# A change to a kernel

A Trainium2 kernel in raw Bass. Each change is traced through the code before it is run; then its result is given, and at the end why.

## The inputs

From the reference program:

~~~python
D_MODEL = 1024
BATCH = 1
SEQ = 256
DEPTH = 2
HEAD_DIM = 64
N_HEADS = D_MODEL // HEAD_DIM
H_DSA = N_HEADS // 2
H_FOX = N_HEADS - H_DSA
D_LATENT = D_MODEL // 8
H_IDX = 8
D_IDX = 64
TOPK_MAX = 256
Q_BLOCK = 128
D_FF = ((8 * D_MODEL // 3 + 127) // 128) * 128
N_BUCKETS = 32
MAX_DISTANCE = 128
EPS = 1e-6
NEG = -1e30
kernel_name = 'hybrid_dsa_fox_macaron'
_drawn_inputs = setup_inputs
def setup_inputs(seed: int = 0) -> dict:
    key = jax.random.key(seed)
    ks = jax.random.split(key, 20)
    in_width = H_DSA * HEAD_DIM + D_LATENT + H_IDX * D_IDX + D_IDX + H_IDX + 3 * H_FOX * HEAD_DIM + H_FOX
    f32 = jnp.float32
    def nrm(k, shape, fan_in):
        return jax.random.normal(k, shape, f32) * (fan_in ** -0.5)
    def gain(k, shape):
        return 1.0 + 0.05 * jax.random.normal(k, shape, f32)
    return {
        'x': jax.random.normal(ks[0], (BATCH, SEQ, D_MODEL), f32),
        'ffn1_norm': gain(ks[1], (DEPTH, D_MODEL)),
        'ffn1_gate': nrm(ks[2], (DEPTH, D_MODEL, D_FF), D_MODEL),
        'ffn1_up': nrm(ks[3], (DEPTH, D_MODEL, D_FF), D_MODEL),
        'ffn1_down': nrm(ks[4], (DEPTH, D_FF, D_MODEL), D_FF),
        'mix_norm': gain(ks[5], (DEPTH, D_MODEL)),
        'w_in': nrm(ks[6], (DEPTH, D_MODEL, in_width), D_MODEL),
        'b_forget': 2.0 + 3.0 * jax.random.uniform(ks[7], (DEPTH, H_FOX), f32),
        'ckv_norm': gain(ks[8], (DEPTH, D_LATENT)),
        'w_uk': nrm(ks[9], (DEPTH, D_LATENT, H_DSA, HEAD_DIM), D_LATENT),
        'w_uv': nrm(ks[10], (DEPTH, D_LATENT, H_DSA, HEAD_DIM), D_LATENT),
        'w_out': nrm(ks[11], (DEPTH, D_MODEL, D_MODEL), D_MODEL),
        'ffn2_norm': gain(ks[12], (DEPTH, D_MODEL)),
        'ffn2_gate': nrm(ks[13], (DEPTH, D_MODEL, D_FF), D_MODEL),
        'ffn2_up': nrm(ks[14], (DEPTH, D_MODEL, D_FF), D_MODEL),
        'ffn2_down': nrm(ks[15], (DEPTH, D_FF, D_MODEL), D_FF),
        'rel_bias': 0.5 * jax.random.normal(ks[16], (N_BUCKETS, H_DSA), f32),
        'final_norm': gain(ks[17], (D_MODEL,)),
    }
def setup_inputs(seed=0):
    import zlib
    import numpy as np
    out = dict(_drawn_inputs(seed))
    spreads = {}
    factors = {}
    for name, (base, spread) in spreads.items():
        noise = np.random.default_rng([zlib.crc32(name.encode()), seed]).standard_normal(out[name].shape)
        drawn = base * np.exp(spread * noise) if base else spread * noise
        out[name] = __import__('jax').numpy.asarray(drawn.astype(out[name].dtype))
    for name, factor in factors.items():
        out[name] = (out[name] * factor).astype(out[name].dtype)
    return out
~~~

## The kernel

This version passes the check below. Parts that the changes do not touch are left out, as marked.

~~~python
from contextlib import ExitStack
import numpy as np
import concourse.bass as bass
from concourse import mybir
F32 = mybir.dt.float32
F32R = mybir.dt.float32r
BF16 = mybir.dt.bfloat16
ALU = mybir.AluOpType
ACT = mybir.ActivationFunctionType
P = 128
D = 1024
S = 256
S3 = 3 * P
DEPTH = 2
NB = S // P
KT = D // P
HD = 64
NH = 8
# ... lines 19 to 21 left out
NBUCKET = 32
# ... lines 23 to 27 left out
SCALE = HD ** -0.5
W_SCALE = NH ** -0.5
UNIT = 1024
FRONT = 2 * UNIT
CHUNK = 3 * UNIT
MIXC = 12
LC = 2 * NF + MIXC
# ... lines 35 to 41 stand in the diff
NEXT = [(MIX_USED[0], MIX_USED[1][0]), ((FRONT, UNIT), FRONT)] * (DEPTH - 1) + [(MIX_USED[0], MIX_USED[1][0]), ((0, 0), 0)]
KI, QI, KA, QA, FX = 0, 1, 5, 9, 13
NFEAT = 21
NQI = KA - QI
NTILE = 1 + NFEAT - QA
# ... lines 47 to 59 stand in the diff
            return ctx.enter_context(nc.sbuf_tensor(name, shape, dt))
        def sems(names):
            return [ctx.enter_context(nc.semaphore(n)) for n in names.split()]
# ... lines 63 to 67 left out
        xhi, xlo = xboth[:, :, 0:S], xboth[:, :, S:2 * S]
        ones = sb("ones", [P, P])
        diag = sb("diag", [P, NB, P])
# ... lines 71 to 78 stand in the diff
        mhalf = sb("mhalf", [P, NB])
        gains_all = sb("gains_all", [P, DEPTH, NG])
        fgain = sb("fgain", [P, D])
# ... lines 82 to 86 left out
        cst = sb("cst", [P, NC])
        nident = sb("nident", [P, P], BF16)
        bias = sb("bias", [P, NH, S])
        feat = sb("feat", [P, NFEAT, S])
        xn = feat[:, NFEAT - 9:NFEAT - 1, :].rearrange("p a t -> p (a t)").rearrange("p (b d) -> p b d", b=NB)
# ... lines 92 to 98 stand in the diff
        mz = sb("mz", [P, NB, NH])
        ez = sb("ez", [P, NB, NH])
        lz = sb("lz", [P, NB, NH])
# ... lines 102 to 105 left out
        chi = sb("chi", [P, S], F32R)
        clo = sb("clo", [P, S], F32R)
        score = sb("score", [P, S3])
        top8 = sb("top8", [P, NB, 8])
        drop = sb("drop", [P, S3], BF16)
        lg = sb("lg", [P, 4, S3])
# ... lines 112 to 115 left out
        pr = sb("pr", [P, 4, S3])
        relu = pr
        prT = sb("prT", [P, 2, S3])
# ... lines 119 to 123 left out
        warm = sb("warm", [P, NB])
        spare = sb("spare", [P, 2 * NB])
        ident = cst[:, C_ID:C_ID + P]
# ... lines 127 to 135 stand in the diff
        ps = ctx.enter_context(nc.psum_tensor("ps", [P, 8, 512], F32))
        GU = 4
        ROWS_FFN, ROWS_MIX = 2, 7
        CB = 2
        KIB = 0
        TABB = 3
        WARMB = 6
        WFB = 3
        SUM, CUMQ = 1, S
        LOGB, TURNB, PVB, FILLB, VALB = 6, 5, 4, 2, 0
        NPAIR = NH
        front_in, back_in = sems("front_in0 front_in1"), sems("back_in0 back_in1")
        lead_in, x_in = sems("lead_in0 lead_in1"), sems("x_in0 x_in1")
        lead_hi, id_in = sems("lead_hi id_in")
        table_in, const_in, rb_in, gain_in, fgain_in = sems("table_in const_in rb_in gain_in fgain_in")
        table_out, bias_in, out_done = sems("table_out bias_in out_done")
        half_set, nident_set, rb_set, tab_mm, tab_sb = sems(
            "half_set nident_set rb_set tab_mm tab_sb")
        hi_front, hi_back = sems("hi_front hi_back")
        w_front, w_back = sems("w_front w_back")
# ... lines 156 to 167 stand in the diff
        wft_out, wf_mm, cn_out, chi_out, clo_out = sems("wft_out wf_mm cn_out chi_out clo_out")
        idx_mm, relu_out, score_out, top_step, drop_out = sems("idx_mm relu_out score_out top_step drop_out")
        va_mm, va_out, vf_mm, vf_out = sems("va_mm va_out vf_mm vf_out")
        qk_mm, lg_out, mt_out, nm_out, pr_out = sems("qk_mm lg_out mt_out nm_out pr_out")
        tr_mm, prT_out, pv_mm = sems("tr_mm prT_out pv_mm")
        rinv_out, prn_out, othi_out, otlo_out = sems("rinv_out prn_out othi_out otlo_out")
        (fin_out,) = sems("fin_out")
# ... lines 175 to 182 left out
        def _(sp):
            sp.dma_start(X[:, 0, :], x[:, 0, :]).then_inc(x_in[0], 16)
            sp.dma_start(X[:, 1, :], x[:, 1, :]).then_inc(x_in[1], 16)
            for g in range(2):
                sp.dma_start(raw[:, 0, g * UNIT:(g + 1) * UNIT], stream[0, :, g * UNIT:(g + 1) * UNIT]).then_inc(lead_in[g], 16)
            def load_front(s, i):
                sp.dma_start(raw[:, s, 0:FRONT], stream[bass.ds(i * 2 + s, 1), :, 0:FRONT].rearrange(
                    "a p n -> (a p) n")).then_inc(front_in[s], 16)
            def load_back(s, i):
                sp.dma_start(raw[:, s, FRONT:CHUNK], stream[bass.ds(i * 2 + s, 1), :, FRONT:CHUNK].rearrange(
                    "a p n -> (a p) n")).then_inc(back_in[s], 16)
            def reload(i):
                for s in range(2):
                    sp.wait_ge(w_front, (i * 2 + s - 1) * 2)
                    load_front(s, i)
                    sp.wait_ge(w_back, i * 2 + s - 1)
                    load_back(s, i)
            load_front(1, 0)
            load_back(0, 0)
# ... lines 202 to 219 stand in the diff
                    at = slice(j * 512, (j + 1) * 512)
                    sp.wait_ge(fin_out, 2 * b + j + 1)
                    sp.dma_start(out[b, :, at], xn[:, b, at]).then_inc(out_done, 16)
            sp.wait_ge(out_done, 16 * NB * 2)
        @block.gpsimd
        def _(pool):
# ... lines 226 to 233 left out
            def share(l, hh):
                n, s = l * 2 * NH + hh + 1, hh % 4
                pool.wait_ge(pr_out, n)
                nc.gpsimd.tensor_tensor(rinv[:, :, hh], rsum[:, :, hh], mone[:, :], ALU.pow).then_inc(rinv_out, 1)
                pool.wait_ge(rinv_out, n)
                for b, at, m in ((0, slice(0, P), P), (1, slice(P, S3), S)):
                    t = nc.gpsimd.tensor_tensor(pr[:, s, at], pr[:, s, at], rinv[:, b, hh:hh + 1].to_broadcast([P, m]),
                                                ALU.mult)
                t.then_inc(prn_out, 1)
            pool.wait_ge(rb_in, 16)
            pool.wait_ge(table_in, 16)
            nc.gpsimd.tensor_copy(rbhi, rb).then_inc(rb_set, 1)
            nc.gpsimd.tensor_copy(onehot_r, onehot).then_inc(rb_set, 1)
            pool.wait_ge(rb_set, 2)
            nc.gpsimd.tensor_tensor(rblo, rb, rbhi.bitcast(F32), ALU.subtract).then_inc(rb_set, 1)
# ... lines 249 to 259 stand in the diff
            power(DEPTH * 3)
        @block.scalar
        def _(act):
            def split_front(l, k, i=0, used=FRONT):
                act.wait_ge(front_in[k % 2], front_arrivals(l, k, i))
                for at in (slice(0, used // 2), slice(used // 2, used)):
                    nc.scalar.copy(whi[:, k % 2, at], raw[:, k % 2, at]).then_inc(hi_front, 1)
            def split_back(l, k, i=0, used=UNIT):
# ... lines 268 to 274 left out
            def norm(n, g, l, first=False):
                squares(n, 0)
                for k in range(KT):
                    if k % 2 == 0:
                        act.wait_ge(xt_mm, n * (KT // 2) + (k // 2 + 1))
                    nc.scalar.mul(xhi[:, k, :], ps[:, 4 + k // 2, S * (k % 2):S * (k % 2) + S],
                                  gains_all[:, l, g + k:g + k + 1]).then_inc(xhi_out, 1)
                if first:
                    act.wait_ge(lead_in[1], 16)
                    nc.scalar.copy(whi[:, 0, UNIT:FRONT], raw[:, 0, UNIT:FRONT]).then_inc(hi_front, 2)
# ... lines 285 to 287 left out
            def ffn(l, phase):
                k0 = phase * (NF + MIXC)
                def step(f, i=0, back=UNIT, front=FRONT):
                    s, n = f % 2, l * (2 * NF) + i * 2 + (phase * NF + f)
# ... lines 292 to 306 left out
                    if front:
                        act.wait_ge(front_done, n + 1)
                        split_front(l, k0 + f + 2, i, front)
# ... lines 310 to 320 stand in the diff
            def mix(l):
                def front(m):
                    split_front(l, NF + m, used=MIX_USED[m][0] if m < MIXC else FRONT)
                def back(m):
                    split_back(l, NF + m, used=MIX_USED[m][1] if m < MIXC else UNIT)
                def probs(hh):
                    act.wait_ge(nm_out, l * 2 * NH + hh + 1)
                    t = hh % 4
                    if hh >= 4:
                        act.wait_ge(tr_mm, l * 2 * NH + hh - 3)
                    nc.scalar.activation(pr[:, t, 0:P], lg[:, t, 0:P], ACT.Exp, bias=nm[:, t, 0:1],
                                         scale=SCALE, accum_out=rsum[:, 0, hh:hh + 1])
                    nc.scalar.activation(pr[:, t, P:S3], lg[:, t, P:S3], ACT.Exp, bias=nm[:, t, 1:2],
                                         scale=SCALE, accum_out=rsum[:, 1, hh:hh + 1]).then_inc(pr_out, 1)
                def out_high(p):
                    act.wait_ge(pv_mm, l * NPAIR + p + 1)
                    nc.scalar.copy(ohi[:, p, :], ps[:, PVB, 0:S]).then_inc(othi_out, 1)
# ... lines 338 to 343 stand in the diff
                query_out(QI)
                act.wait_ge(az_out, l + 1)
                nc.scalar.activation(ez[:], az[:], ACT.Exp, scale=-1.0).then_inc(ez_out, 1)
                act.wait_ge(ez_out, l + 1)
                nc.scalar.activation(lz[:], ez[:], ACT.Ln, bias=1.0).then_inc(lz_out, 1)
                act.wait_ge(c_mm, l + 1)
                front(2)
                act.wait_ge(feat_mm, l * NFEAT + (KI + 1))
# ... lines 352 to 360 stand in the diff
                front(3)
                query_out(QI + 3)
                def relu_head(h):
# ... lines 364 to 366 left out
                    nc.scalar.activation(relu[:, h % 4, :], ps[:, (6, 2)[h // 2 % 2] + h % 2, 0:S3], ACT.Relu,
                                         scale=SCALE * W_SCALE).then_inc(relu_out, 1)
# ... lines 369 to 375 left out
                relu_head(2)
                relu_head(3)
                key_out(KA + 2)
# ... lines 379 to 384 stand in the diff
                back(3)
                front(4)
                act.wait_ge(feat_mm, l * NFEAT + (QA + 1))
# ... lines 388 to 396 left out
                for p in range(NPAIR + 2):
# ... lines 398 to 414 left out
                    if p == 4:
                        act.wait_ge(vf_mm, l * 2 * 4 + 2 * 4)
                        for b in range(NB):
                            nc.scalar.mul(val[:, b, D // 2:D], ps[:, VALB + b, :], rstd[:, b:b + 1]).then_inc(vf_out, 1)
# ... lines 419 to 428 left out
                    if p == 8:
                        act.wait_ge(wo_mm, l * 2 * KT + 10)
                        front(12)
                        act.wait_ge(wo_mm, l * 2 * KT + 12)
# ... lines 433 to 441 stand in the diff
            act.wait_ge(gain_in, 16)
            for l in range(DEPTH):
                norm(l * 3, G_FFN1, l, first=l == 0)
# ... lines 445 to 454 left out
        def _(pe):
# ... lines 456 to 473 left out
            def lead(n):
                for g in range(2):
# ... lines 476 to 479 left out
                    for k in range(KT):
                        if g == 0:
                            pe.wait_ge(xhi_out, n + k + 1)
                        nc.tensor.matmul(ps[:, g, 0:S], whi[:, 0, g * UNIT + k * P:g * UNIT + (k + 1) * P], xhi[:, k, :],
                                         start=k == 0, stop=False)
                    pe.wait_ge(w_front, g + 1)
                    for k in range(KT):
                        nc.tensor.matmul(ps[:, g, 0:S], wlo[:, 0, g * UNIT + k * P:g * UNIT + (k + 1) * P], xhi[:, k, :],
                                         start=False, stop=False)
                for k in range(KT):
                    pe.wait_ge(xlo_out, n + k + 1)
                    last = [nc.tensor.matmul(ps[:, g, 0:S], whi[:, 0, g * UNIT + k * P:g * UNIT + (k + 1) * P], xlo[:, k, :],
                                             start=False, stop=k == KT - 1) for g in range(2)]
                return last
            def relative_bias():
                pe.wait_ge(rb_set, 3)
                nc.tensor.matmul(ps[0:NH, TABB, 0:TAB], rbhi, onehot_r, start=True, stop=False)
                nc.tensor.matmul(ps[0:NH, TABB, 0:TAB], rblo, onehot_r, start=False, stop=True).then_inc(tab_mm, 1)
            def w(s, at, n):
                return whi[:, s, at:at + n], wlo[:, s, at:at + n]
            def xt(k, b=None):
                at = slice(0, S) if b is None else slice(b * P, (b + 1) * P)
# ... lines 502 to 522 left out
            def ffn(l, phase):
                k0 = phase * (NF + MIXC)
                def up(f, i=0):
                    s, n = f % 2, l * (2 * NF) + i * 2 + (phase * NF + f)
                    if f == 0:
                        if (l, phase) == (0, 0):
# ... lines 529 to 534 left out
                        gate, up = first([(ps[:, g, 0:S], lambda k, g=g: w(0, g * UNIT + k * P, P)) for g in range(2)],
                                         l * (3 * KT) + 2 * phase * KT)
# ... lines 537 to 539 left out
                    for g in range(2):
                        if f >= 3:
                            if g == 0:
                                pe.wait_ge(gsum_out, l * (2 * NF - 2) + i * 2 + (phase * (NF - 1) + f - 2))
                            else:
                                pe.wait_ge(usum_out, l * (2 * NF - 4) + i * 2 + (phase * (NF - 2) + f - 2))
                        front_here(l, k0 + f, i, g)
                        for k in range(KT):
                            if f == 1 and g == 0 and k == KT // 2:
                                spread_rows(l * 3 + 2 * phase, ROWS_FFN)
                            if f == NF - 1 and g == 1:
                                t = three(ps[:, GU + 2 * s + 1, 0:S], w(s, UNIT + k * P, P), xt(k), k == 0, k == KT - 1)
                            else:
                                t = wide(GU + 2 * s + g, w(s, g * UNIT + k * P, P), k)
                        t.then_inc((gate_mm, front_done)[g], 1)
                def down(f, i=0):
                    s, n = f % 2, l * (2 * NF) + i * 2 + (phase * NF + f)
# ... lines 557 to 567 left out
                if (l, phase) == (0, 0):
                    pe.wait_ge(tab_sb, 1)
                down(0)
                with pe.Fori(0, NF // 2 - 2) as i:
# ... lines 572 to 580 left out
            def mix(l):
# ... lines 582 to 604 left out
                def project(k, b, s, at):
                    a = ohi[:, k, b * P:(b + 1) * P], olo[:, k, b * P:(b + 1) * P]
                    for j in range(2):
                        t = three(ps[:, 2 * b + j, :], a, w(s, at + j * 512, 512), k == 0, k == KT - 1)
                        if (k, b, j) == (KT - 1, 1, 0):
                            t.then_inc(acc_mm, 1)
                    t.then_inc(wo_mm, 1)
                def logits(p):
                    g, h2 = divmod(p, NH // 2)
                    q, key = (QA + h2, KA + h2) if g == 0 else (FX + 2 * h2, FX + 2 * h2 + 1)
                    if p:
                        pe.wait_ge(lg_out, l * 2 * NH + 2 * p)
                    if g:
                        pe.wait_ge(feat_out, l * NTILE + (7 + 2 * h2))
# ... lines 619 to 634 stand in the diff
                        pe.wait_ge(prT_out, l * 2 * NH + hh)
                    for j in range(3):
                        t = nc.tensor.transpose(ps[:, TURNB, j * P:(j + 1) * P], pr[:, hh % 4, j * P:(j + 1) * P], ident)
                    t.then_inc(tr_mm, 1)
                def attend(p):
# ... lines 640 to 644 left out
                    for i in range(2):
                        v = slice((2 * p + i) * HD, (2 * p + i + 1) * HD)
                        nc.tensor.matmul(ps[i * HD:(i + 1) * HD, PVB, 0:S], val[:, 0, v], prT[:, i, 0:S],
                                         start=True, stop=False)
                    for i in range(2):
                        v = slice((2 * p + i) * HD, (2 * p + i + 1) * HD)
                        t = nc.tensor.matmul(ps[i * HD:(i + 1) * HD, PVB, P:S], val[:, 1, v], prT[:, i, S:S3],
                                             start=False, stop=True)
                    t.then_inc(pv_mm, 1)
                def token_major():
                    pe.wait_ge(wft_out, l + 1)
                    for b in range(NB):
                        t = nc.tensor.matmul(ps[:, WFB, b * 2 * NH:(b + 1) * 2 * NH], wft[:, b * P:(b + 1) * P],
# ... lines 658 to 668 left out
                t, u = first([(ps[:, CB, 0:S], lambda k: w(0, k * P, P)),
                              (ps[0:KW, KIB, 0:S], lambda k: w(0, KT * P + k * KW, KW))], l * (3 * KT) + KT)
# ... lines 671 to 673 left out
                tile(QI + 1, front(1), UNIT, token_major)
                tile(QI + 2, back(1), FRONT, latent_rows)
                pe.wait_ge(logf_out, l + 1)
                for b in range(NB):
                    nc.tensor.matmul(ps[0:NH, SUM, 0:S], logf[:, b, :], tri[:, b, :], start=b == 0, stop=b == 1)
                for b in range(NB):
                    for r in range(b + 1):
                        t = nc.tensor.matmul(ps[:, SUM, CUMQ + b * NH:CUMQ + (b + 1) * NH], tri[:, r, b * P:(b + 1) * P],
                                             logf[:, r, :], start=r == 0, stop=r == b)
                t.then_inc(cum_mm, 1)
                s = front(2)
                tile(QI + 3, s, 0)
                def index(h2, bank):
                    pe.wait_ge(qi_out, l * NQI + (h2 + 1))
                    if h2 >= 2:
                        pe.wait_ge(relu_out, l * NH + 2 * (h2 - 1))
                    for i in range(2):
                        rows = slice(HD * i, HD * i + HD)
                        nc.tensor.matmul(ps[:, bank + i, 0:P], feat[rows, QI + h2, 0:P], feat[rows, KI, 0:P],
                                         start=True, stop=True)
                    for i in range(2):
                        rows = slice(HD * i, HD * i + HD)
                        nc.tensor.matmul(ps[:, bank + i, P:S3], feat[rows, QI + h2, P:S], feat[rows, KI, :],
# ... lines 697 to 699 left out
                pe.wait_ge(z_out, l + 1)
                def key(j):
# ... lines 702 to 705 left out
                    three(ps[:, GU + j % 2, 0:S], w(s, UNIT + (j - KA) * P, P), (chi[:, :], clo[:, :]),
                          True, True).then_inc(feat_mm, 1)
                index(0, 6)
                index(1, 2)
                pe.wait_ge(clo_out, l + 1)
# ... lines 711 to 716 stand in the diff
                t.then_inc(va_mm, 1)
                index(2, 6)
                key(KA + 2)
# ... lines 720 to 724 left out
                tile(QA + 2, front(3), UNIT)
# ... lines 726 to 728 left out
                tile(FX + 1, front(4), UNIT)
# ... lines 730 to 738 left out
                tile(FX + 4, front(5), UNIT, bank=FILLB)
# ... lines 740 to 743 left out
                tile(FX + 7, front(6), UNIT, bank=FILLB)
# ... lines 745 to 751 left out
                value(1, 0, s, UNIT)
# ... lines 753 to 755 left out
                value(1, 1, s, UNIT)
                back(7)
                value(2, 0, s, FRONT)
# ... lines 759 to 765 stand in the diff
                value(3, 0, s, 0)
                turn(6)
                value(3, 1, s, 0)
# ... lines 769 to 774 left out
                project(0, 0, s, 0)
                project(0, 1, s, 0)
                turn(8)
                pe.wait_ge(otlo_out, l * NPAIR + 2)
                project(1, 0, s, UNIT)
# ... lines 780 to 782 left out
                project(1, 1, s, UNIT)
                back(9)
                pe.wait_ge(otlo_out, l * NPAIR + 3)
                project(2, 0, s, FRONT)
                turn(10)
                project(2, 1, s, FRONT)
# ... lines 789 to 793 left out
                project(3, 0, s, 0)
                project(3, 1, s, 0)
                turn(12)
# ... lines 797 to 804 stand in the diff
                turn(14)
                project(5, 1, s, FRONT)
                turn(15)
                s = front(11)
                pe.wait_ge(otlo_out, l * NPAIR + 7)
                project(6, 0, s, 0)
                attend(7)
                project(6, 1, s, 0)
                back(11)
# ... lines 814 to 822 stand in the diff
                norm(l * 3)
                ffn(l, 0)
                norm(l * 3 + 1)
# ... lines 826 to 829 left out
        def _(dve):
            def split_front(l, k, i=0, used=FRONT, halves=(0, 1)):
                for half in halves:
                    s, at = k % 2, slice(half * (used // 2), (half + 1) * (used // 2))
                    dve.wait_ge(hi_front, chunk(l, k, i) * 2 + (half + 1))
                    nc.vector.tensor_tensor(wlo[:, s, at], raw[:, s, at], whi[:, s, at].bitcast(F32),
                                            ALU.subtract).then_inc(w_front, 1)
            def split_back(l, k, i=0, used=UNIT):
                s, at = k % 2, slice(FRONT, FRONT + used)
                dve.wait_ge(hi_back, chunk(l, k, i) + 1)
                nc.vector.tensor_tensor(wlo[:, s, at], raw[:, s, at], whi[:, s, at].bitcast(F32),
                                        ALU.subtract).then_inc(w_back, 1)
# ... lines 842 to 844 left out
            def mean(n, b):
                dve.wait_ge(ss_out, n * NB + b + 1)
                nc.vector.tensor_scalar(ms[:, b:b + 1], ss[:, b:b + 1], 1.0 / D, EPS, ALU.mult, ALU.add
                                        ).then_inc(ms_out, 1)
            def norm(n, g, l, k, bank, first=False):
                if first:
                    dve.wait_ge(lead_in[0], 16)
                    nc.vector.tensor_copy(whi[:, 0, 0:UNIT], raw[:, 0, 0:UNIT]).then_inc(lead_hi, 1)
                    dve.wait_ge(lead_hi, 1)
                    nc.vector.tensor_tensor(wlo[:, 0, 0:UNIT], raw[:, 0, 0:UNIT], whi[:, 0, 0:UNIT].bitcast(F32),
                                            ALU.subtract).then_inc(w_front, 1)
                for t in range(KT):
                    if t % 2 == 0:
                        dve.wait_ge(xhi_out, n * KT + (t + 2))
                    nc.vector.scalar_tensor_tensor(
                        out=xlo[:, t, :], in0=ps[:, 4 + t // 2, S * (t % 2):S * (t % 2) + S],
                        scalar=gains_all[:, l, g + t:g + t + 1], in1=xhi[:, t, :].bitcast(F32),
                        op0=ALU.mult, op1=ALU.subtract).then_inc(xlo_out, 1)
# ... lines 863 to 870 left out
                for b in range(NB):
                    dve.wait_ge(rstd_out, n * NB + b + 1)
                    t = nc.vector.tensor_scalar(diag[:, b, :], ident, rstd[:, b:b + 1], None, ALU.mult)
# ... lines 874 to 880 left out
            def residual(b, j, factor):
                at = slice(j * 512, (j + 1) * 512)
                nc.vector.scalar_tensor_tensor(out=X[:, b, at], in0=ps[:, 2 * b + j, :], scalar=factor,
                                               in1=X[:, b, at], op0=ALU.mult, op1=ALU.add).then_inc(x_ready, 1)
            def ffn(l, phase):
                k0 = phase * (NF + MIXC)
                def step(f, i=0, back=UNIT, front=FRONT):
                    s, n = f % 2, l * (2 * NF) + i * 2 + (phase * NF + f)
                    dve.wait_ge(gate_mm, n + 1)
                    if f == 0:
                        nc.vector.tensor_tensor(hg[:, s, :], ps[:, 0, 0:S], rows[:, :], ALU.mult).then_inc(hg_out, 1)
                    else:
                        m, bank = l * (2 * NF - 2) + i * 2 + (phase * (NF - 1) + f), GU + 2 * s
                        dve.wait_ge(glo_out, m)
                        nc.vector.tensor_tensor(gsum[:, s, :], ps[:, bank, 0:S], glo[:, s, :], ALU.add).then_inc(gsum_out, 1)
                        dve.wait_ge(gsum_out, m)
                        nc.vector.tensor_tensor(hg[:, s, :], gsum[:, s, :], rows[:, :], ALU.mult).then_inc(hg_out, 1)
                    dve.wait_ge(hg_out, n + 1)
                    nc.vector.tensor_tensor(ur[:, s, :], hg[:, s, :], rows[:, :], ALU.mult).then_inc(ur_out, 1)
                    dve.wait_ge(sig_out, n + 1)
                    dve.wait_ge(ur_out, n + 1)
                    nc.vector.tensor_tensor(ht[:, s, :], ur[:, s, :], sig[:, s, :], ALU.mult).then_inc(ht_out, 1)
# ... lines 903 to 905 left out
                    else:
                        u = l * (2 * NF - 4) + i * 2 + (phase * (NF - 2) + f)
                        dve.wait_ge(ulo_out, u)
                        nc.vector.tensor_tensor(usum[:, s, :], ps[:, bank + 1, 0:S], ulo[:, s, :], ALU.add
# ... lines 910 to 912 left out
                    dve.wait_ge(ht_out, n + 1)
                    nc.vector.tensor_tensor(hf[:, s, :], ht[:, s, :], up, ALU.mult).then_inc(h_out, 1)
                    dve.wait_ge(hhi_out, n + 1)
                    nc.vector.tensor_tensor(hlo[:, s, :], hf[:, s, :], hhi[:, s, :].bitcast(F32), ALU.subtract
# ... lines 917 to 923 left out
                with dve.Fori(0, NF // 2 - 2) as i:
                    step(2, i)
                    step(3, i)
                (front, back), after = NEXT[l * 2 + phase]
                step(NF - 2, front=front)
                step(NF - 1, back=back, front=0)
                dve.wait_ge(acc_mm, l * 5 + (3 * phase + 1))
                residual(0, 0, 0.5)
                residual(0, 1, 0.5)
                dve.wait_ge(acc_mm, l * 5 + (3 * phase + 2))
                residual(1, 0, 0.5)
                dve.wait_ge(back_done, l * (2 * NF) + (phase + 1) * NF)
                residual(1, 1, 0.5)
            def mix(l):
                def front(m, halves=(0, 1)):
                    split_front(l, NF + m, used=MIX_USED[m][0] if m < MIXC else FRONT, halves=halves)
                def back(m):
                    split_back(l, NF + m, used=MIX_USED[m][1] if m < MIXC else UNIT)
                def take(r0, r1):
                    ats = slice(0, P), slice(P, S3)
# ... lines 944 to 952 left out
                            wait_apart(top_step, n + (b + 1), NB + b)
                            nc.vector.match_replace(score[:, ats[b]], top8[:, b, :], score[:, ats[b]], TAKEN
                                                    ).then_inc(top_step, 1)
# ... lines 956 to 964 stand in the diff
                    dve.wait_ge(lg_out, l * 2 * NH + (hh + 1))
                    if g == 0:
                        nc.vector.tensor_scalar(nm[:, s, :], mx[:, s, :], -SCALE, None, ALU.mult).then_inc(nm_out, 1)
                    else:
                        nc.vector.scalar_tensor_tensor(out=mt[:, s, :], in0=mx[:, s, :], scalar=SCALE,
                                                       in1=cumq[:, :, h], op0=ALU.mult, op1=ALU.add).then_inc(mt_out, 1)
                        dve.wait_ge(mt_out, l * NH + (h + 1))
                        nc.vector.tensor_tensor(nm[:, s, :], cumq[:, :, h], mt[:, s, :], ALU.subtract).then_inc(nm_out, 1)
                def turned(hh):
                    dve.wait_ge(tr_mm, l * 2 * NH + (hh + 1))
                    nc.vector.tensor_copy(prT[:, hh % 2, :], ps[:, TURNB, 0:S3]).then_inc(prT_out, 1)
                def out_low(p):
                    dve.wait_ge(othi_out, l * NPAIR + (p + 1))
                    nc.vector.tensor_tensor(olo[:, p, :], ps[:, PVB, 0:S], ohi[:, p, :].bitcast(F32), ALU.subtract
                                            ).then_inc(otlo_out, 1)
                def tile_out(j, bank=GU):
                    dve.wait_ge(feat_mm, l * NFEAT + j + 1)
                    nc.vector.tensor_tensor(feat[:, j, :], ps[:, bank + j % 2, 0:S], rows[:, :], ALU.mult
                                            ).then_inc(feat_out, 1)
                dve.wait_ge(const_in, 16)
# ... lines 985 to 991 stand in the diff
                back(1)
                dve.wait_ge(wf_mm, l + 1)
                for b in range(NB):
                    at = b * 2 * NH
                    nc.vector.tensor_scalar(wf[:, b, :], ps[:, WFB, at:at + NH], rstd[:, b:b + 1],
                                            rstd[:, b:b + 1], ALU.mult, ALU.mult)
                    t = nc.vector.scalar_tensor_tensor(out=zf[:, b, :], in0=ps[:, WFB, at + NH:at + 2 * NH],
                                                       scalar=rstd[:, b:b + 1], in1=gains_all[:, l, G_BF:G_BF + NH],
                                                       op0=ALU.mult, op1=ALU.add)
                t.then_inc(z_out, 1)
                dve.wait_ge(z_out, l + 1)
                nc.vector.tensor_scalar(mz[:], zf[:], 0.0, None, ALU.min)
                nc.vector.scalar_tensor_tensor(out=az[:], in0=zf[:], scalar=-1.0, in1=zf[:], op0=ALU.mult,
                                               op1=ALU.max).then_inc(az_out, 1)
                dve.wait_ge(css_mm, l + 1)
                nc.vector.tensor_scalar(cms[:, :], ps[:, CB, 0:NB], 1.0 / P, EPS, ALU.mult, ALU.add).then_inc(cms_out, 1)
                dve.wait_ge(crstd_out, l + 1)
                for b in range(NB):
                    t = nc.vector.tensor_scalar(diag[:, b, :], ident, crstd[:, b:b + 1], None, ALU.mult)
                t.then_inc(cdiag_out, 1)
                dve.wait_ge(lz_out, l + 1)
                nc.vector.tensor_tensor(logf[:], mz[:], lz[:], ALU.subtract).then_inc(logf_out, 1)
                dve.wait_ge(crows_mm, l + 1)
                nc.vector.tensor_tensor(cn, ct, ps[:, CB, 0:S], ALU.mult).then_inc(cn_out, 1)
# ... lines 1016 to 1028 stand in the diff
                nc.vector.scalar_tensor_tensor(out=clo[:], in0=cn, scalar=gains_all[:, l, G_CKV:G_CKV + 1],
                                               in1=chi[:].bitcast(F32), op0=ALU.mult, op1=ALU.subtract
                                               ).then_inc(clo_out, 1)
                front(3)
                for h in range(NH):
# ... lines 1034 to 1036 left out
                    for b, at, n in ((0, slice(0, P), P), (1, slice(P, S3), S)):
                        t = nc.vector.scalar_tensor_tensor(
                            out=score[:, at], in0=relu[:, h % 4, at], scalar=wf[:, b, h:h + 1],
                            in1=score[:, at] if h else cmask[:, S - n:S], op0=ALU.mult, op1=ALU.add)
# ... lines 1041 to 1070 left out
                dve.wait_ge(bias_in, 16)
# ... lines 1072 to 1112 left out
                residual(0, 1, 1.0)
                dve.wait_ge(acc_mm, l * 5 + 3)
                residual(1, 0, 1.0)
# ... lines 1116 to 1122 stand in the diff
                dve.wait_ge(x_in[b], 16)
                nc.vector.memset(spare[:, b:b + 1], 0.0).then_inc(x_ready, 2)
            for l in range(DEPTH):
# ... lines 1126 to 1131 left out
            def close(b, j):
                at = slice(j * 512, (j + 1) * 512)
                nc.vector.scalar_tensor_tensor(out=xn[:, b, at], in0=X[:, b, at], scalar=rstd[:, b:b + 1],
                                               in1=fgain[:, at], op0=ALU.mult, op1=ALU.mult).then_inc(fin_out, 1)
            mean(DEPTH * 3, 0)
            dve.wait_ge(fgain_in, 16)
# ... lines 1138 to 1144 left out
def bucket(dist):
    dist, exact = max(dist, 0), NBUCKET // 2
    if dist < exact:
        return dist
    ratio = MAXDIST // exact
# ... lines 1150 to 1164 stand in the diff
def by_k(w, n):
    layers, k, cols = w.shape
    return w.reshape(layers, k // P, P, cols // n, n).transpose(0, 3, 2, 1, 4).reshape(layers, cols // n, P, -1)
def lay_out(a):
    f = np.float32
    stream = np.zeros((DEPTH, LC, P, CHUNK), f)
    for name, at in (("ffn1", 0), ("ffn2", NF + MIXC)):
        stream[:, at:at + NF, :, 0:UNIT] = by_k(a[name + "_gate"], P)
        stream[:, at:at + NF, :, UNIT:FRONT] = by_k(a[name + "_up"], P)
        stream[:, at:at + NF, :, FRONT:] = a[name + "_down"].reshape(DEPTH, NF, P, D)
    w = a["w_in"]
    hw = NH * HD
    at = np.cumsum([0, hw, P, NH * HD, HD, NH, hw, hw, hw, NH])
# ... lines 1178 to 1181 left out
    place = {
        0: [np.concatenate([by_k(c, P)[:, 0], by_k(np.concatenate([ki, wi, fl], 2), KW)[:, 0]], 2)],
        1: [qi[:, 0], qi[:, 1], qi[:, 2]],
        2: [qi[:, 3], np.concatenate([a["w_uk"].reshape(DEPTH, P, hw), a["w_uv"].reshape(DEPTH, P, hw)], 2), qa[:, 0]],
# ... lines 1186 to 1189 left out
        7: [fv[:, :, i * UNIT:(i + 1) * UNIT] for i in range(3)],
        8: [fv[:, :, 3 * UNIT:]],
# ... lines 1192 to 1195 left out
    for m, parts in place.items():
        for i, part in enumerate(parts):
            if part is not None:
                stream[:, NF + m, :, i * UNIT:i * UNIT + part.shape[2]] = part
    gains = np.zeros((P, DEPTH, NG), f)
# ... lines 1201 to 1204 left out
    return {
        "x": np.ascontiguousarray(a["x"].reshape(NB, P, D).transpose(1, 0, 2)),
        "stream": stream.reshape(NCHUNK, P, CHUNK),
        "gains": gains,
        "final_gain": np.ascontiguousarray(np.broadcast_to(a["final_norm"][None], (P, D))),
        "consts": shape_constants(),
        "rel_bias": np.ascontiguousarray(a["rel_bias"]),
    }
def kernel(**inputs):
    import concourse.bacc as bacc
    from concourse.bass_utils import run_bass_kernel_spmd
    arrays = lay_out({k: np.asarray(v) for k, v in inputs.items()})
# ... lines 1217 to 1219 left out
    table = nc.dram_tensor("table", (NH, P * TAB), F32, kind="Internal").ap()
    trunk(nc, *args, out, table)
    r = run_bass_kernel_spmd(nc, [arrays], core_ids=[0])
    return r.results[0]["out"].reshape(1, S, D)
~~~

## The check

Each version is built for the chip and then run in the instruction-level simulator with its race detector on. The run must end, and the outputs must be finite and agree with the reference within bounds. A version can fail by a data race, a semaphore race, a deadlock, NaN or inf, wrong values, a read of memory that it has not written, or a refusal by the build. The simulator fills memory that was never written with NaN and refuses most reads of bytes that still belong to an earlier tile.

## Change 1, to the kernel above

~~~diff
--- before.py
+++ after.py
@@ -35,7 +35,6 @@
 NCHUNK = DEPTH * LC
 TAB = 384
 TINY = 8
-LO = 64
 KW = HD + 2 * NH
 MIX_USED = [(KT * (P + KW), TINY), (FRONT, UNIT), (FRONT, UNIT), (FRONT, UNIT), (FRONT, UNIT), (FRONT, UNIT),
             (FRONT, TINY), (FRONT, UNIT), (UNIT, TINY), (FRONT, UNIT), (FRONT, UNIT), (UNIT, UNIT)]
@@ -47,13 +46,11 @@
 G_FFN1, G_MIX, G_FFN2, G_CKV, G_BF = 0, KT, 2 * KT, 3 * KT, 3 * KT + 1
 NG = G_BF + NH
 C_ID = 0
-C_OH = C_ID + P
-C_RB = C_OH + TAB
-C_CM = C_RB + NH
+C_CM = C_ID + P
 C_NC = C_CM + S
 C_U = C_NC + S3
-C_E = C_U + NB * S
-NC = C_E + NH * P
+NC = C_U + NB * S
+C_OH = NC
 def trunk(nc, x, stream, gains, final_gain, consts, rel_bias, out, table):
     with ExitStack() as ctx:
         def sb(name, shape, dt=F32):
@@ -71,8 +68,7 @@
         rows = sb("rows", [P, S])
         ur = sb("ur", [P, 2, S])
         ht = sb("ht", [P, 2, S])
-        pickr = sb("pickr", [LO + NH, NH, P], F32R)
-        nc2 = sb("nc2", [LO + NH, S3], F32R)
+        decay = sb("decay", [P, NH, S3])
         ss = sb("ss", [P, NB])
         ms = sb("ms", [P, NB])
         rstd = sb("rstd", [P, NB])
@@ -92,7 +88,8 @@
         val = sb("val", [P, NB, D])
         gsum, usum, glo, ulo = (val[:, i // 2, i % 2 * 512:i % 2 * 512 + 512].rearrange("p (a t) -> p a t", a=2)
                                 for i in range(4))
-        wft = sb("wft", [2 * NH, S])
+        wft = decay[0:2 * NH, 1, 0:S]
+        ncum = decay[0:NH, 2, 0:S]
         wf = sb("wf", [P, NB, NH])
         zf = sb("zf", [P, NB, NH])
         az = sb("az", [P, NB, NH])
@@ -127,9 +124,8 @@
         cmask = cst[:, C_CM:C_CM + S]
         noncausal = cst[:, C_NC:C_NC + S3]
         tri = cst[:, C_U:C_U + NB * S].rearrange("p (b t) -> p b t", b=NB)
-        pick = cst[0:LO + NH, C_E:C_E + NH * P].rearrange("p (h q) -> p h q", h=NH)
-        onehot = cst[0:NBUCKET, C_OH:C_OH + TAB]
-        rb = cst[0:NBUCKET, C_RB:C_RB + NH]
+        onehot = decay[0:NBUCKET, 0, :]
+        rb = decay[0:NBUCKET, 1, 0:NH]
         onehot_r = ohi[0:NBUCKET, 0:2, :].rearrange("p a t -> p (a t)")[:, 0:TAB]
         rbhi, rblo = (olo[0:NBUCKET, 0, i * NH:(i + 1) * NH] for i in range(2))
         tab = prT[0:NH, 0, :]
@@ -156,12 +152,13 @@
         front_done, back_done = sems("front_done back_done")
         x_ready, ss_out, ms_out, rstd_out, diag_out, rows_mm, rows_out = sems(
             "x_ready ss_out ms_out rstd_out diag_out rows_mm rows_out")
-        ones_set, nc2_set, pickr_set, ur_out, ht_out, nchi_out = sems("ones_set nc2_set pickr_set ur_out ht_out nchi_out")
+        ones_set, zero_set, ur_out, ht_out = sems("ones_set zero_set ur_out ht_out")
         xt_mm, xhi_out, xlo_out = sems("xt_mm xhi_out xlo_out")
         gate_mm, glo_out, gsum_out, ulo_out, usum_out = sems("gate_mm glo_out gsum_out ulo_out usum_out")
         sig_out, hg_out, h_out, hhi_out, hlo_out, acc_mm = sems("sig_out hg_out h_out hhi_out hlo_out acc_mm")
         feat_mm, feat_out, ka_out, qi_out, wo_mm = sems("feat_mm feat_out ka_out qi_out wo_mm")
-        ncum_out, nclo_out, z_out, az_out, ez_out, lz_out, logf_out = sems("ncum_out nclo_out z_out az_out ez_out lz_out logf_out")
+        ncum_out, ncum_in, decay_in, decay_set = sems("ncum_out ncum_in decay_in decay_set")
+        z_out, az_out, ez_out, lz_out, logf_out = sems("z_out az_out ez_out lz_out logf_out")
         cum_mm, cum_out = sems("cum_mm cum_out")
         c_mm, ct_out, csq_out, css_mm, cms_out, crstd_out, cdiag_out, crows_mm = sems(
             "c_mm ct_out csq_out css_mm cms_out crstd_out cdiag_out crows_mm")
@@ -202,18 +199,7 @@
             load_back(1, 0)
             sp.dma_start(cst[:, C_CM:NC], consts[:, C_CM:NC]).then_inc(const_in, 16)
             reload(1)
-            sp.wait_ge(tab_sb, 1)
-            sp.dma_start(table[:, 0:TAB], tab).then_inc(table_out, 16)
-            reload(2)
-            sp.wait_ge(table_out, 16)
-            sp.dma_start(table[:, TAB:P * TAB].rearrange("h (p y) -> h p y", y=TAB),
-                         table[:, 0:TAB].unsqueeze(1).to_broadcast([NH, P - 1, TAB])).then_inc(table_out, 16)
-            reload(3)
-            sp.wait_ge(table_out, 32)
-            skew = table[:, P - 1:P - 1 + P * (TAB - 1)].rearrange("h (p y) -> p h y", y=TAB - 1)
-            sp.dma_start(bias[:, :, :], skew[:, :, 0:S]).then_inc(bias_in, 16)
-            sp.dma_start(fgain[:, :], final_gain).then_inc(fgain_in, 16)
-            with sp.Fori(4, NCHUNK // 2) as i:
+            with sp.Fori(2, NCHUNK // 2) as i:
                 reload(i)
             for b in range(NB):
                 for j in range(2):
@@ -249,11 +235,14 @@
             for l in range(DEPTH):
                 power(l * 3)
                 power(l * 3 + 1)
-                if l == 0:
-                    pool.wait_ge(const_in, 16)
-                    nc.gpsimd.tensor_copy(pickr[:], pick).then_inc(pickr_set, 1)
                 pool.wait_ge(cms_out, l + 1)
                 nc.gpsimd.tensor_tensor(crstd[:, :], cms[:, :], mhalf[:, :], ALU.pow).then_inc(crstd_out, 1)
+                pool.wait_ge(decay_in, (l + 1) * 32)
+                pool.wait_ge(const_in, 16)
+                for at in (slice(0, P), slice(S, S3)):
+                    t = nc.gpsimd.tensor_tensor(decay[:, :, at], decay[:, :, at],
+                                                cmask[:, P:S].unsqueeze(1).to_broadcast([P, NH, P]), ALU.add)
+                t.then_inc(decay_set, 1)
                 for hh in range(2 * NH):
                     share(l, hh)
                 power(l * 3 + 2)
@@ -310,11 +299,17 @@
                 if (l, phase) == (0, 0):
                     act.wait_ge(tab_mm, 1)
                     nc.scalar.mul(tab, ps[0:NH, TABB, 0:TAB], 1.0 / SCALE).then_inc(tab_sb, 1)
+                    act.wait_ge(tab_sb, 1)
+                    act.dma_start(table[:, 0:TAB], tab).then_inc(table_out, 16)
                 step(0)
                 step(1)
                 with act.Fori(0, NF // 2 - 2) as i:
                     step(2, i)
                     step(3, i)
+                if (l, phase) == (0, 0):
+                    act.wait_ge(table_out, 16)
+                    act.dma_start(table[:, TAB:P * TAB].rearrange("h (p y) -> h p y", y=TAB),
+                                  table[:, 0:TAB].unsqueeze(1).to_broadcast([NH, P - 1, TAB])).then_inc(table_out, 16)
                 (front, back), after = NEXT[l * 2 + phase]
                 step(NF - 2, front=front)
                 step(NF - 1, back=back, front=after)
@@ -338,6 +333,11 @@
                 def query_out(j):
                     act.wait_ge(feat_mm, l * NFEAT + j + 1)
                     nc.scalar.copy(feat[:, j, :], ps[:, GU + j % 2, 0:S]).then_inc(qi_out, 1)
+                if l == 0:
+                    act.wait_ge(table_out, 32)
+                    skew = table[:, P - 1:P - 1 + P * (TAB - 1)].rearrange("h (p y) -> p h y", y=TAB - 1)
+                    act.dma_start(bias[:, :, :], skew[:, :, 0:S]).then_inc(bias_in, 16)
+                    act.dma_start(fgain[:, :], final_gain).then_inc(fgain_in, 16)
                 back(1)
                 act.wait_ge(ct_out, l + 1)
                 nc.scalar.activation(csq, ct, ACT.Square).then_inc(csq_out, 1)
@@ -352,9 +352,10 @@
                 back(2)
                 query_out(QI + 1)
                 act.wait_ge(cum_mm, l + 1)
-                for at, n in ((0, P), (P, S)):
-                    t = nc.scalar.mul(nc2[0:NH, at:at + n], ps[0:NH, SUM, 0:n], -1.0 / SCALE)
-                t.then_inc(nchi_out, 1)
+                nc.scalar.mul(ncum, ps[0:NH, SUM, 0:S], -1.0 / SCALE).then_inc(ncum_out, 1)
+                act.wait_ge(ncum_out, l + 1)
+                act.wait_ge(bias_in, 16)
+                act.dma_start(table[:, 0:S], ncum).then_inc(ncum_in, 16)
                 act.wait_ge(cn_out, l + 1)
                 nc.scalar.mul(chi[:, :], cn, gains_all[:, l, G_CKV:G_CKV + 1]).then_inc(chi_out, 1)
                 query_out(QI + 2)
@@ -379,6 +380,10 @@
                 key_out(KA + 3)
                 for h in range(4, NH):
                     relu_head(h)
+                act.wait_ge(ncum_in, (l + 1) * 16)
+                for at, n in ((0, P), (P, S)):
+                    act.dma_start(decay[:, :, at:at + n], table[:, 0:n].unsqueeze(0).to_broadcast([P, NH, n])
+                                  ).then_inc(decay_in, 16)
                 act.wait_ge(va_mm, l + 1)
                 for b in range(NB):
                     nc.scalar.copy(val[:, b, 0:D // 2], ps[:, b, :]).then_inc(va_out, 1)
@@ -433,9 +438,9 @@
                         back(12)
                 act.wait_ge(wo_mm, l * 2 * KT + 14)
                 front(13)
-            act.dma_start(cst[:, 0:C_OH], consts[:, 0:C_OH]).then_inc(id_in, 16)
+            act.dma_start(cst[:, 0:C_CM], consts[:, 0:C_CM]).then_inc(id_in, 16)
             act.dma_start(gains_all[:, :, :], gains).then_inc(gain_in, 16)
-            act.dma_start(onehot, consts[0:NBUCKET, C_OH:C_RB]).then_inc(table_in, 16)
+            act.dma_start(onehot, consts[0:NBUCKET, C_OH:C_OH + TAB]).then_inc(table_in, 16)
             act.dma_start(rb, rel_bias).then_inc(rb_in, 16)
             act.wait_ge(half_set, 1)
             nc.scalar.activation(warm[:], mhalf[:, 0:NB], ACT.Sigmoid)
@@ -619,16 +624,14 @@
                     for i in range(2):
                         if g == 0:
                             nc.tensor.matmul(ps[:, LOGB + i, 0:S3], nident[:], drop[:], start=True, stop=True)
-                        else:
-                            nc.tensor.matmul(ps[:, LOGB + i, 0:S3], pickr[:, 2 * h2 + i, :], nc2[:, :], start=True, stop=True)
                     for i in range(2):
                         rows = slice(HD * i, HD * i + HD)
                         nc.tensor.matmul(ps[:, LOGB + i, 0:P], feat[rows, q, 0:P], feat[rows, key, 0:P],
-                                         start=False, stop=True, skip_group_check=True)
+                                         start=g == 1, stop=True, skip_group_check=True)
                     for i in range(2):
                         rows = slice(HD * i, HD * i + HD)
                         nc.tensor.matmul(ps[:, LOGB + i, P:S3], feat[rows, q, P:S], feat[rows, key, :],
-                                         start=False, stop=True, skip_group_check=True).then_inc(qk_mm, 1)
+                                         start=g == 1, stop=True, skip_group_check=True).then_inc(qk_mm, 1)
                 def turn(hh):
                     pe.wait_ge(prn_out, l * 2 * NH + (hh + 1))
                     if hh:
@@ -711,6 +714,7 @@
                 key(KA)
                 key(KA + 1)
                 pe.wait_ge(cum_out, l + 1)
+                pe.wait_ge(ncum_out, l + 1)
                 for b in range(NB):
                     t = three(ps[:, b, :], (chi[:, b * P:(b + 1) * P], clo[:, b * P:(b + 1) * P]),
                               w(s, UNIT + 512, 512), True, True)
@@ -759,7 +763,6 @@
                 turn(4)
                 value(2, 1, s, FRONT)
                 turn(5)
-                pe.wait_ge(pickr_set, 1)
                 logits(4)
                 attend(2)
                 s = front(8)
@@ -797,8 +800,8 @@
                 pe.wait_ge(otlo_out, l * NPAIR + 5)
                 project(4, 0, s, UNIT)
                 turn(13)
+                project(4, 1, s, UNIT)
                 attend(6)
-                project(4, 1, s, UNIT)
                 back(10)
                 pe.wait_ge(otlo_out, l * NPAIR + 6)
                 project(5, 0, s, FRONT)
@@ -814,9 +817,9 @@
                 pe.wait_ge(otlo_out, l * NPAIR + 8)
                 project(7, 0, s, FRONT)
                 project(7, 1, s, FRONT)
-            pe.wait_ge(nc2_set, 1)
-            for i in range(10):
-                nc.tensor.matmul(ps[:, WARMB, 0:S3], nc2[:, 0:P], nc2[:, :], start=True, stop=True)
+            pe.wait_ge(zero_set, 1)
+            for i in range(14):
+                nc.tensor.matmul(ps[:, WARMB, 0:S], chi[:, 0:P], chi[:, :], start=True, stop=True)
             pe.wait_ge(id_in, 16)
             pe.wait_ge(ones_set, 1)
             for l in range(DEPTH):
@@ -956,9 +959,11 @@
                 def maxima(hh):
                     g, h = divmod(hh, NH)
                     s, bank = hh % 4, LOGB + hh % 2
+                    if hh == NH:
+                        dve.wait_ge(decay_set, l + 1)
                     wait_apart(qk_mm, l * 2 * NH + (hh + 1))
                     for b, at, n in ((0, slice(0, P), P), (1, slice(P, S3), S)):
-                        add = (bias[:, h, S - n:S] if g == 0 else cmask[:, S - n:S])
+                        add = bias[:, h, S - n:S] if g == 0 else decay[:, h, at]
                         t = nc.vector.tensor_tensor_reduce(lg[:, s, at], ps[:, bank, at], add, 1.0, LOWEST,
                                                            ALU.add, ALU.max, mx[:, s, b:b + 1])
                     t.then_inc(lg_out, 1)
@@ -985,7 +990,7 @@
                 dve.wait_ge(c_mm, l + 1)
                 nc.vector.tensor_tensor(ct, ps[:, CB, 0:S], rows[:, :], ALU.mult).then_inc(ct_out, 1)
                 dve.wait_ge(feat_mm, l * NFEAT + KI + 1)
-                nc.vector.tensor_copy(wft[:, :], ps[HD:KW, KIB, 0:S]).then_inc(wft_out, 1)
+                nc.vector.tensor_copy(wft, ps[HD:KW, KIB, 0:S]).then_inc(wft_out, 1)
                 for half in (slice(0, HD), slice(HD, P)):
                     t = nc.vector.tensor_tensor(feat[half, KI, :], ps[0:HD, KIB, 0:S], rows[0:HD, :], ALU.mult)
                 t.then_inc(feat_out, 1)
@@ -1016,13 +1021,7 @@
                 front(2, (0,))
                 front(2, (1,))
                 back(2)
-                dve.wait_ge(nc2_set, 1)
-                dve.wait_ge(nchi_out, l + 1)
-                for at, n in ((0, P), (P, S)):
-                    t = nc.vector.scalar_tensor_tensor(
-                        out=nc2[LO:LO + NH, at:at + n], in0=ps[0:NH, SUM, 0:n], scalar=-1.0 / SCALE,
-                        in1=nc2[0:NH, at:at + n].bitcast(F32), op0=ALU.mult, op1=ALU.subtract)
-                t.then_inc(nclo_out, 1)
+                dve.wait_ge(cum_mm, l + 1)
                 nc.vector.tensor_copy(cumq[:].rearrange("p b h -> p (b h)"),
                                       ps[:, SUM, CUMQ:CUMQ + NB * NH]).then_inc(cum_out, 1)
                 dve.wait_ge(chi_out, l + 1)
@@ -1116,7 +1115,7 @@
                 dve.wait_ge(wo_mm, l * 2 * KT + 2 * KT)
                 residual(1, 1, 1.0)
             nc.vector.memset(ones[:], 1.0).then_inc(ones_set, 1)
-            nc.vector.memset(nc2[:].bitcast(F32), 0.0).then_inc(nc2_set, 1)
+            nc.vector.memset(chi[:].bitcast(F32), 0.0).then_inc(zero_set, 1)
             dve.wait_ge(id_in, 16)
             nc.vector.tensor_scalar(nident[:], ident, NEG, None, ALU.mult).then_inc(nident_set, 1)
             for b in range(NB):
@@ -1150,15 +1149,13 @@
     steps = sum(dist ** exact >= exact ** exact * ratio ** k for k in range(1, exact + 1))
     return min(exact + steps, NBUCKET - 1)
 def shape_constants():
-    c = np.zeros((P, NC), np.float32)
+    c = np.zeros((P, NC + TAB), np.float32)
     row, col = np.arange(P)[:, None], np.arange(P)[None, :]
     c[:, C_ID:C_ID + P] = row == col
     c[:, C_CM + P:C_CM + S] = np.where(col > row, np.float32(NEG), np.float32(0))
     c[:, C_NC:C_NC + P] = c[:, C_NC + 2 * P:C_NC + S3] = col > row
     for b in range(NB):
         c[:, C_U + b * S:C_U + (b + 1) * S] = b * P + row <= np.arange(S)[None, :]
-    for h in range(NH):
-        c[[h, LO + h], C_E + h * P:C_E + (h + 1) * P] = 1
     for y in range(TAB):
         c[bucket(2 * P - 1 - y), C_OH + y] = 1
     return c
~~~

### Trace

1. The hunks, in diff order.
- Constants: `LO`, `C_RB` and `C_E` go. `C_CM = C_ID + P`, `NC = C_U + NB * S`, and `C_OH = NC` lies past the end of `cst`.
- Buffers: `pickr` and `nc2` go, and `decay` [P, 8, 384] comes. `wft`, `ncum`, `onehot` and `rb` become views of it.
- Semaphores: `zero_set`, `ncum_in`, `decay_in` and `decay_set` come. `nc2_set`, `pickr_set`, `nchi_out` and `nclo_out` go.
- SP: table, bias and fgain DMAs leave; the loop starts at 2.
- Pool: adds the causal mask to `decay`, then increments `decay_set`.
- ACT: issues the table, bias, fgain, `ncum` and `decay` DMAs, and writes `ncum` from bank SUM=1.
- Startup DMAs: ident is now `consts[:, 0:C_CM]`, and onehot comes from `C_OH:C_OH + TAB`.
- PE: logits for g=1 lose the pick matmul and use start=True. A `ncum_out` wait is added, the `pickr_set` wait is gone, `attend(6)` follows `project(4, 1)`, and the warm matmuls use `chi`.
- DVE: `maxima` adds `decay`, the `nc2` low part is gone, and the `cumq` copy waits `cum_mm`. The memset goes to `chi`.
- Host: constants have NC + TAB columns.

2. Space per partition. Added: 8·384·4 = 12288 B. Removed: pickr 8·128·4 = 4096, nc2 384·4 = 1536, wft 256·4 = 1024, and cst (384 + 8 + 1024)·4 = 5664, in all 12320 B. The total falls by 32 B. Four semaphores are removed and four added.

3. Are the startup constants still complete? `cst[:, 0:C_CM]` is ident, and SP loads `C_CM:NC`. Onehot is read from columns NC to NC+383 of an array NC+384 wide. `c[bucket(...), C_OH + y]` fills them. `rb` comes from `rel_bias`. Closed.

4. Do the views of `decay` collide? `rb` is slot 1, partitions 0-31, columns 0-7; `wft` is slot 1, partitions 0-15. Pool reads rb up to `rb_set` 3. PE waits `rb_set` 3, increments `tab_mm`, ACT increments `tab_sb`, and PE waits `tab_sb` before `down(0)`. DVE reaches `tensor_copy(wft, ...)` only after waiting for later PE work. The onehot reads end by the same chain. `ncum` is slot 2 and overlaps neither.

5. The `decay` DMAs cover all slots, `wft` and `ncum` included. PE reads `wft` in `token_major`, before `index(...)`. ACT's `relu_head` for h=4..7 follows the index matmuls, which come after it in PE's program order; matmuls complete in that order. The DMA reading `ncum` is over at `act.wait_ge(ncum_in, (l + 1) * 16)`: 16, then 32. Closed for SBUF.

6. DRAM `table`. The first write gives `table_out` 16, and ACT waits 16 before the replicating DMA. It waits 32 before the skew read. The new write of `table[:, 0:S]` overlaps the skew, which starts at column 127, but `act.wait_ge(bias_in, 16)` precedes it. Layer 1's write follows layer 0's reads through `decay_in` 32, Pool `decay_set`, DVE `maxima`, `nm_out` and ACT `probs`. The `tab` source in `prT` has been read by `table_out` 16, and `turned` comes far later.

7. Two decay DMAs share `decay_in`; can a partial count pass? Pool waits for 32, then 64, the full sum of everything issued. Columns 0:128 get keys 0-127 and columns 128:384 get keys 0-255. Pool adds `cmask[:, P:S]` on 0:128 and 256:384, the diagonal blocks. Columns 128:256 need zero mask. This equals the old `cmask[:, S - n:S]`. Each Pool core works its own partitions in order, so the last instruction's `decay_set` covers the first. `maxima` at hh=8 waits `decay_set` 1, then 2.

8. Values: old logits were qk − cum/SCALE in high and low parts, plus cmask. The new ones are qk plus fp32 −cum/SCALE plus the mask. `nm` is still −SCALE·max. Closed.

9. Bits in banks 6 and 7 for g=1. Columns 0:128 are written with start=True, then columns 128:384 with start=True. The Trainium skill's PSUM page says the flag clears bits over the bank, never data. Each region is one complete matmul, so nothing accumulates afterwards. Heads i=0 and i=1 use different banks, so row tiles 0 and 64 do not share one. `qk_mm` still rises by 2.

10. Deadlock? ACT issues the decay DMAs before `va_mm` and needs only `ncum_in`. Pool has posted `crstd_out` before waiting on `decay_in`. PE's new `ncum_out` wait needs ACT past `cum_mm`, which PE posted earlier. `project(4, 1)` needs what `project(4, 0)` already waited for, and posts `wo_mm` earlier than before. `attend(6)` still precedes `project(5, 0)`. SP's reloads depend on split counts alone. No cycle.

11. Warm-up: DVE memsets `chi`, and PE waits `zero_set` 1. ACT rewrites `chi` only after PE work later than the 14 matmuls. Closed.

12. PSUM bank 1, the removed `nchi_out` wait. PE increments `cum_mm` after writing SUM columns 0:256 and CUMQ columns 256:272. ACT: `act.wait_ge(cum_mm, l + 1)`, then `nc.scalar.mul(ncum, ps[0:NH, SUM, 0:S], ...)`. DVE: `dve.wait_ge(cum_mm, l + 1)`, then `tensor_copy(cumq..., ps[:, SUM, CUMQ:...])`. Does anything order these two reads? DVE's preceding waits are `hi_front` for `front(2)` and `hi_back` for `back(2)`, both posted by ACT before the mul. ACT's `query_out(QI + 1)` and `cum_mm` waits are on PE, with nothing from a DVE step after `back(2)`. `ncum_out` is waited on by PE and ACT, never by DVE before its copy. DVE's next ACT wait, `chi_out`, is after the copy. The old code had `dve.wait_ge(nchi_out, l + 1)` between them.

13. Is that harmful, both being reads? Columns differ, but both touch bank 1, quadrant 0 (ACT partitions 0-7, DVE 0-127). The Trainium skill's PSUM page counts a ScalarE read with a VectorE read in one bank and quadrant as a collision, disjoint columns included, with wrong data possible. Timing: ACT runs a 256-column copy and then a 256-column mul after `back(2)`; DVE runs its low-part subtraction and then a short copy. They may overlap or miss, and nothing orders them in either layer. Elsewhere `xlo` waits `xhi_out` at t+2, both halves of a bank, so there the engines are kept apart by bank.

14. The later write of bank 1 by the value matmuls is safe: PE waits both `cum_out` and `ncum_out`.

15. Weighing. SBUF aliases, DRAM reuse, counts, mask and accumulation all close. The one open place is step 12: two engines in PSUM bank 1 with no order between them, met first in layer 0's mix. It is certain as a missing order and only possible as an overlap in time, and a detector that ignores pairs of reads would let it through. The forecast is a PSUM bank conflict, with substantial doubt.

Verdict before the run: it fails with a data race (chance of passing: 45 in 100).

### Result

The version failed with a data race.

~~~text
PsumBankConflict: PSUM bank conflict (core 0): Activation READ(ps) and the earlier DVE READ(ps) both use PSUM bank 1, partitions 0-31, and nothing orders them: the earlier instruction is DVE instruction #278 and engine Activation is only synchronized with DVE instructions through #273.
Prior Instruction I-4959 : DVE TensorCopy wait:S[cum_mm]>=1 out=[dt.float32@cumq_set:[[16, 128], [1, 16]]] in=[dt.float32@ps_set+768:[[4096, 128], [1, 16]]]  update:S[cum_out]++1
Current Instruction I-512 : ACT Activation wait:S[cum_mm]>=1 out=[dt.float32@decay_set+768:[[3072, 8], [1, 256]]] in=[dt.float32@ps_set+512:[[4096, 8], [1, 256]], 0, -8, 0] func=ActivationFunctionType.Identity  update:S[ncum_out]++1
~~~

## Trying a fix

Step 12 found this fault: the Activation read is the `ncum` mul, the DVE read is #278, the `cumq` copy, and Activation is synchronized only through #273. Bank 1, partitions 0-31, needs an order. A DVE wait on `ncum_out`, where `nchi_out` stood, supplies it.

~~~diff
--- before.py
+++ after.py
@@ -1022,5 +1022,5 @@
                 front(2, (1,))
                 back(2)
-                dve.wait_ge(cum_mm, l + 1)
+                dve.wait_ge(ncum_out, l + 1)
                 nc.vector.tensor_copy(cumq[:].rearrange("p b h -> p (b h)"),
                                       ps[:, SUM, CUMQ:CUMQ + NB * NH]).then_inc(cum_out, 1)
~~~

`ncum_out` rises once per layer when the mul has completed, and the mul itself waits for `cum_mm`, so the copy follows both the matmuls and the ACT read. The mul needs no DVE step after `back(2)`, as with the old wait, so no cycle arises. No space or count changes. The remaining risk is a second fault among the `decay` views, the `table` reuse or left-out lines; steps 4 to 11 found none. Chance of passing: 85 in 100.

The patched version passed the check.

The run confirms that the `ncum_out` wait orders the pair in both layers and that nothing else in the change fails the check; the patched version was not run on a chip. The patch cures the fault. It gives up only the freedom of the mul and the `cumq` copy to run in either order. PE's own `ncum_out` wait is now redundant. By the printed lines ACT could instead wait for `cum_out` before the mul, untested.

## Why change 1 failed

The rule is the Trainium skill's PSUM page: a ScalarE read and a VectorE read in one bank and quadrant at the same time collide, even at disjoint columns, and can return wrong data. Before the change `dve.wait_ge(nchi_out, l + 1)` kept the two reads of `SUM` apart; it left with the `nc2` low part. A chip would be harmed if the reads overlap in time; whether they do was not tested.

The trace in hindsight. The forecast was right. Step 12 decided it, and the message reports exactly its pair. Step 13 supplied the rule, and step 15 left open whether a detector would let a pair of reads through; the result settles that it does not. The 32 B fall of step 2 recounts as 12320 minus 12288. Step 14 holds for the failing version; in the patched version `cum_out` alone carries both reads, though PE still waits for both semaphores. Steps 4 and 11 rest partly on PE and ACT lines that are left out, and the patched version's pass supports their closures in the simulator only.

To carry over. When a change removes a semaphore wait together with the computation it served, list the other accesses that the wait kept apart, and check ScalarE and VectorE reads of one PSUM bank and quadrant as a pair, even at different columns.
